# A change to a kernel

A Trainium2 kernel in Tile for eight cores. Each change is traced through the code before it is run; then its result is given, and at the end why.

## The inputs

From the reference program:

~~~python
D_MODEL = 1024
BATCH = 1
SEQ = 256
DEPTH = 1
SSM_EXPAND = 1
D_INNER = SSM_EXPAND * D_MODEL
SSM_HEAD_DIM = 64
SSM_HEADS = D_INNER // SSM_HEAD_DIM
SSM_GROUPS = 4
D_STATE = 128
CONV_K = 4
CONV_DIM = D_INNER + 2 * SSM_GROUPS * D_STATE
SSD_CHUNK = 128
DT_MIN = 1e-3
DT_MAX = 1e-1
NSA_HEAD_DIM = 64
NSA_HEADS = D_MODEL // NSA_HEAD_DIM
NSA_GROUPS = 4
NSA_REP = NSA_HEADS // NSA_GROUPS
NSA_WIDTH = NSA_HEADS * NSA_HEAD_DIM
NSA_KV_WIDTH = NSA_GROUPS * NSA_HEAD_DIM
CMP_BLOCK = 32
CMP_STRIDE = 16
CMP_HIDDEN = 2 * NSA_HEAD_DIM
SEL_BLOCK = 64
SEL_TOPN = 8
WINDOW = 256
Q_BLOCK = 64
N_EXPERTS = 32
TOP_K = 4
D_EXPERT = D_MODEL
SWIGLU_ALPHA = 1.702
SWIGLU_LIMIT = 7.0
NORM_EPS = 1e-5
IN_WIDTHS = (
    D_INNER,
    CONV_DIM,
    SSM_HEADS,
    NSA_WIDTH,
    NSA_KV_WIDTH, NSA_KV_WIDTH,
    NSA_KV_WIDTH, NSA_KV_WIDTH,
    NSA_KV_WIDTH, NSA_KV_WIDTH,
    3 * NSA_HEADS,
    2 * D_MODEL,
)
IN_DIM = int(sum(IN_WIDTHS))
~~~

The reference program's inputs, by name, type and shape, before any split over the cores:

~~~text
x: bfloat16 [1, 256, 1024]
mix_norm_w: bfloat16 [1, 1024]
w_in: bfloat16 [1, 1024, 7744]
conv_w: bfloat16 [1, 4, 2048]
conv_b: bfloat16 [1, 2048]
dt_bias: bfloat16 [1, 16]
a_log: bfloat16 [1, 16]
d_skip: bfloat16 [1, 16]
ssm_norm_w: bfloat16 [1, 1024]
cmp_pos_k: bfloat16 [1, 32, 64]
cmp_w1_k: bfloat16 [1, 2048, 128]
cmp_w2_k: bfloat16 [1, 128, 64]
cmp_pos_v: bfloat16 [1, 32, 64]
cmp_w1_v: bfloat16 [1, 2048, 128]
cmp_w2_v: bfloat16 [1, 128, 64]
w_branch_ssm: bfloat16 [1, 1024, 1024]
w_branch_nsa: bfloat16 [1, 1024, 1024]
w_out: bfloat16 [1, 1024, 1024]
ffn_norm_w: bfloat16 [1, 1024]
router_w: bfloat16 [1, 1024, 32]
router_b: bfloat16 [1, 32]
w_gate_up: bfloat16 [1, 32, 1024, 2048]
b_gate_up: bfloat16 [1, 32, 2048]
w_down: bfloat16 [1, 32, 1024, 1024]
b_down: bfloat16 [1, 32, 1024]
final_norm_w: bfloat16 [1024]
~~~

## The kernel

This version passes the check below.

~~~python
from contextlib import ExitStack
from concourse import mybir
import concourse.bass as bass
AF = mybir.ActivationFunctionType
ALU = mybir.AluOpType
AX = mybir.AxisListType
BF = mybir.dt.bfloat16
F32 = mybir.dt.float32
G8 = [list(range(8))]
EPS = 1e-5
NEG = -1e30
CAP = 64
NCH = 18
DEPTH_DMA = 3
def input_shard_spec():
    e = ("core_a", "core_b", "hbm")
    return {
        "w_gate_up": (None, e, None, None),
        "b_gate_up": (None, e, None),
        "w_down": (None, e, None, None),
        "b_down": (None, e, None),
    }
def kernel(tc, ins, outs):
    nc = tc.nc
    V, S, T, GP, SY = nc.vector, nc.scalar, nc.tensor, nc.gpsimd, nc.sync
    pid = nc.partition_id()
    grp = pid // 2
    ds = bass.ds
    def dep(a, b):
        tc.add_manual_dep(
            a.ins, b.ins.name,
            mybir.DependencyInfo(mybir.DependencyClass.Sync, mybir.DependencyReason.DATA),
            reason="prefetch depth",
        )
    def gather(dst, src):
        with tc.collective(replica_groups=G8, shared_outs=[dst], sems=1) as cc:
            (r,) = cc.sems
            inc = cc.remote_dma_broadcast_einops(dst, src, remote_sem=r, repeat="R p f -> S p R f")
            cc.wait_inc(r, inc, acquire=[dst])
    wp = tc.sbuf_pool(name="wch", bufs=NCH)
    sp = tc.sbuf_pool(name="perm", bufs=1)
    with wp as wpool, sp as pool, ExitStack() as mixst:
        def tl(shape, dt, name):
            return pool.tile(shape, dt, name=name)
        ptl = tl
        biasw = tl([128, 2048], BF, "biasw")
        bdn = tl([128, 1024], BF, "bdn")
        x2sb = tl([128, 2, 128], F32, "x2sb")
        cols = tl([128, 64], F32, "cols")
        fwrow = tl([128, 128], BF, "fwrow")
        ident = tl([128, 128], BF, "ident")
        selE = tl([128, 4, CAP], BF, "selE")
        heT = tl([128, 8, 4 * CAP], BF, "heT")
        CT = tl([128, 2, 256], BF, "CT")
        clT = tl([128, 256], BF, "clT")
        mhalf = tl([128, 2], F32, "mhalf")
        GP.memset(mhalf[:], -0.5)
        mix = mixst.enter_context(tc.sbuf_pool(name="mix", bufs=1))
        def tl(shape, dt, name):
            return mix.tile(shape, dt, name=name)
        x_sb = tl([128, 2, 1024], BF, "x_sb")
        SY.dma_start(out=x_sb[:], in_=ins["x"][0].rearrange("(a p) d -> p a d", p=128))
        w_in = ins["w_in"]
        def wcols(dst, off, n):
            return SY.dma_start(out=dst, in_=w_in[0, :, off].rearrange("(k p) c -> p k c", p=128))
        rows = tl([64, 128], BF, "rows")
        S.dma_start(out=rows[0:8, :], in_=ins["mix_norm_w"][0].rearrange("(k p) -> k p", p=128))
        S.dma_start(out=rows[8:16, :], in_=ins["ffn_norm_w"][0].rearrange("(k p) -> k p", p=128))
        for i, base in enumerate((0, 1024, 1536)):
            o = pid * 128 if i == 0 else grp * 128 + base
            GP.dma_start(out=rows[16 + 4 * i:20 + 4 * i, :], in_=ins["conv_w"][0, :, ds(o, 128)])
            GP.dma_start(out=rows[28 + i:29 + i, :], in_=ins["conv_b"][0:1, ds(o, 128)])
        S.dma_start(out=rows[31:47, :], in_=ins["cmp_pos_k"][0].rearrange("(j r) d -> j (r d)", r=2))
        S.dma_start(out=rows[47:63, :], in_=ins["cmp_pos_v"][0].rearrange("(j r) d -> j (r d)", r=2))
        wkvc = tl([128, 8, 128], BF, "wkvc")
        wksw = tl([128, 8, 128], BF, "wksw")
        wq = tl([128, 8, 128], BF, "wq")
        wtok = tl([128, 8, 264], BF, "wtok")
        wxs = tl([128, 8, 128], BF, "wxs")
        wB = tl([128, 8, 128], BF, "wB")
        wC = tl([128, 8, 128], BF, "wC")
        wmg = tl([128, 2, 8, 128], BF, "wmg")
        w1k = tl([128, 16, 128], BF, "w1k")
        w1v = tl([128, 16, 128], BF, "w1v")
        w2k = tl([128, 128], BF, "w2k")
        w2v = tl([128, 64], BF, "w2v")
        wbs = tl([128, 8, 128], BF, "wbs")
        wbn = tl([128, 8, 128], BF, "wbn")
        wo = tl([128, 8, 128], BF, "wo")
        KV = 4112
        wcols(wkvc[:, :, 0:64], ds(grp * 64 + KV, 64), 64)
        wcols(wkvc[:, :, 64:128], ds(grp * 64 + KV + 256, 64), 64)
        wcols(wq[:], ds(pid * 128 + 3088, 128), 128)
        wcols(wksw[:, :, 0:64], ds(grp * 64 + KV + 512, 64), 64)
        wcols(wksw[:, :, 64:128], ds(grp * 64 + KV + 1024, 64), 64)
        SY.dma_start(out=w1k[:], in_=ins["cmp_w1_k"][0].rearrange("(j p) c -> p j c", p=128))
        SY.dma_start(out=w1v[:], in_=ins["cmp_w1_v"][0].rearrange("(j p) c -> p j c", p=128))
        S.dma_start(out=w2k[:, 0:64], in_=ins["cmp_w2_k"][0])
        S.dma_start(out=w2k[:, 64:128], in_=ins["cmp_w2_k"][0])
        S.dma_start(out=w2v[:], in_=ins["cmp_w2_v"][0])
        wcols(wtok[:, :, 0:64], ds(grp * 64 + KV + 768, 64), 64)
        wcols(wtok[:, :, 64:128], ds(grp * 64 + KV + 1280, 64), 64)
        wcols(wtok[:, :, 128:130], ds(pid * 2 + 3072, 2), 2)
        wcols(wtok[:, :, 130:136], ds(pid * 6 + 5648, 6), 6)
        wcols(wtok[:, :, 136:264], ds(pid * 128, 128), 128)
        wcols(wxs[:], ds(pid * 128 + 1024, 128), 128)
        wcols(wB[:], ds(grp * 128 + 2048, 128), 128)
        wcols(wC[:], ds(grp * 128 + 2560, 128), 128)
        wcols(wmg[:, 0], ds(pid * 128 + 5696, 128), 128)
        wcols(wmg[:, 1], ds(pid * 128 + 6720, 128), 128)
        for t_, nm in ((wbs, "w_branch_ssm"), (wbn, "w_branch_nsa"), (wo, "w_out")):
            SY.dma_start(out=t_[:], in_=ins[nm][0, :, ds(pid * 128, 128)].rearrange("(k p) c -> p k c", p=128))
        bc = tl([128, 38], BF, "bc")
        GP.dma_start(out=bc[:, 0:2], in_=ins["dt_bias"][0:1, ds(pid * 2, 2)].partition_broadcast(128))
        GP.dma_start(out=bc[:, 2:4], in_=ins["a_log"][0:1, ds(pid * 2, 2)].partition_broadcast(128))
        GP.dma_start(out=bc[:, 4:6], in_=ins["d_skip"][0:1, ds(pid * 2, 2)].partition_broadcast(128))
        GP.dma_start(out=bc[:, 6:38], in_=ins["router_b"][0:1, :].partition_broadcast(128))
        nwrow = tl([128, 128], BF, "nwrow")
        GP.dma_start(out=nwrow[:], in_=ins["ssm_norm_w"][0:1, ds(pid * 128, 128)].partition_broadcast(128))
        GP.dma_start(
            out=fwrow[:],
            in_=ins["final_norm_w"][ds(pid * 128, 128)].rearrange("(o c) -> o c", o=1).partition_broadcast(128),
        )
        rw = tl([128, 32], BF, "rw")
        GP.dma_start(out=rw[:], in_=ins["router_w"][0, ds(pid * 128, 128), :])
        identf = tl([128, 128], F32, "identf")
        GP.memset(identf[:], 0.0)
        GP.affine_select(out=identf[:], in_=identf[:], compare_op=ALU.not_equal, fill=1.0, base=0,
                         pattern=[[-1, 128]], channel_multiplier=1)
        V.tensor_copy(ident[:], identf[:])
        triu = tl([128, 128], F32, "triu")
        GP.memset(triu[:], 1.0)
        GP.affine_select(out=triu[:], in_=triu[:], compare_op=ALU.is_ge, fill=0.0, base=0,
                         pattern=[[1, 128]], channel_multiplier=-1)
        mk = tl([128, 3, 128], BF, "mk")
        V.memset(mk[:, 1, :], 0.25)
        V.tensor_scalar(mk[:, 0, :], triu[:], 0.25, None, ALU.mult)
        V.tensor_copy(mk[:, 2, :], mk[:, 0, :])
        ustr = tl([128, 128], BF, "ustr")
        V.tensor_sub(ustr[:], triu[:], identf[:])
        onesf = tl([128, 128], F32, "onesf")
        V.memset(onesf[:], 1.0)
        onesb = tl([128, 128], BF, "onesb")
        V.memset(onesb[:], 1.0)
        maskb = tl([128, 3, 128], BF, "maskb")
        GP.memset(maskb[:], 0.0)
        for i in (0, 2):
            GP.affine_select(out=maskb[:, i, :], in_=maskb[:, i, :], compare_op=ALU.is_ge, fill=NEG, base=0,
                             pattern=[[-1, 128]], channel_multiplier=1)
        maskc = tl([128, 2, 16], BF, "maskc")
        GP.memset(maskc[:], 0.0)
        for lt in range(2):
            GP.affine_select(out=maskc[:, lt, :], in_=maskc[:, lt, :], compare_op=ALU.is_ge, fill=NEG,
                             base=128 * lt - 31, pattern=[[-16, 16]], channel_multiplier=1)
        GP.memset(maskc[:, :, 15:16], NEG)
        zt = tl([128, 256], BF, "zt")
        V.memset(zt[:], 0.0)
        iota = tl([128, CAP], F32, "iota")
        GP.iota(iota[:], pattern=[[1, CAP]], base=-1000, channel_multiplier=0,
                allow_small_or_imprecise_dtypes=True)
        GP.memset(selE[:], 0.0)
        GP.affine_select(out=selE[:], in_=selE[:], compare_op=ALU.not_equal, fill=1.0, base=0,
                         pattern=[[-1, 4], [0, CAP]], channel_multiplier=1)
        GP.memset(biasw[:], 0.0)
        GP.dma_start(out=biasw[0:4, :], in_=ins["b_gate_up"][0])
        GP.memset(bdn[:], 0.0)
        GP.dma_start(out=bdn[0:4, :], in_=ins["b_down"][0])
        hist = []
        wgt = []
        def load_chunk(src):
            t = wpool.tile([128, 2048], BF, name="wchunk", tag="wchunk")
            return t
        def load_expert(e):
            res = []
            for m in range(8):
                t = wpool.tile([128, 8, 256], BF, name="wchunk", tag="wchunk")
                d = SY.dma_start(out=t[:], in_=ins["w_gate_up"][0, e, :, m * 256:(m + 1) * 256].rearrange(
                    "(k p) c -> p k c", p=128))
                if len(hist) >= DEPTH_DMA:
                    dep(d, hist[-DEPTH_DMA])
                hist.append(d)
                res.append(t)
            for m in range(4):
                t = wpool.tile([128, 2, 1024], BF, name="wchunk", tag="wchunk")
                d = SY.dma_start(out=t[:], in_=ins["w_down"][0, e, m * 256:(m + 1) * 256, :].rearrange(
                    "(k p) c -> p k c", p=128))
                dep(d, hist[-DEPTH_DMA])
                hist.append(d)
                res.append(t)
            wgt.append(res)
        x2af = tl([128, 8, 194], F32, "x2af")
        x2all = x2af[:].bitcast(BF)
        ffnown = tl([128, 1], F32, "ffnown")
        pp = tc.psum_pool(name="ps", bufs=1)
        ap_ = tc.sbuf_pool(name="tmp", bufs=2)
        with pp as psum, ap_ as tmp:
            def pj(shape, dt=F32):
                return psum.tile(shape, dt, name="pj", tag="pj", bufs=3)
            def ptr(shape, dt=BF):
                return psum.tile(shape, dt, name="ptr", tag="ptr", bufs=2)
            def pS(shape):
                return psum.tile(shape, F32, name="pS", tag="pS", bufs=2)
            ct = ptr([128, 64])
            T.transpose(ct[:, 0:63], rows[0:63, :], ident[0:63, 0:63])
            V.tensor_copy(cols[:, 0:63], ct[:, 0:63])
            V.tensor_copy(ffnown[:], cols[:, ds(pid + 8, 1)])
            posT = tl([128, 32], BF, "posT")
            V.tensor_copy(posT[:], cols[:, 31:63])
            ssx = tl([128, 2], F32, "ssx")
            junk = tl([128, 1024], BF, "junk")
            rx = tl([128, 2], F32, "rx")
            hs = tl([128, 2, 1024], BF, "hs")
            hT = tl([128, 8, 256], BF, "hT")
            for a in range(2):
                S.activation(junk[:], x_sb[:, a, :], AF.Square, accum_out=ssx[:, a:a + 1])
                V.tensor_scalar(rx[:, a:a + 1], ssx[:, a:a + 1], 1.0 / 1024, EPS, ALU.mult, ALU.add)
                GP.tensor_tensor(rx[:, a:a + 1], rx[:, a:a + 1], mhalf[:, 0:1], ALU.pow)
                V.tensor_scalar(hs[:, a, :], x_sb[:, a, :], rx[:, a:a + 1], None, ALU.mult)
                tp = ptr([128, 8, 128])
                for k in range(8):
                    T.transpose(tp[:, k, :], hs[:, a, k * 128:(k + 1) * 128], ident[:])
                V.tensor_tensor(hT[:, :, a * 128:(a + 1) * 128], tp[:],
                                cols[:, 0:8].unsqueeze(2).to_broadcast([128, 8, 128]), ALU.mult)
            def chan(w):
                ps = pj([128, 256])
                for k in range(8):
                    T.matmul(ps[:], lhsT=w[:, k, :], rhs=hT[:, k, :], start=(k == 0), stop=(k == 7))
                return ps
            kcT = []
            ps = chan(wkvc)
            for i in range(2):
                t = tl([128, 256], BF, f"kc{i}")
                V.tensor_copy(t[0:64, :], ps[64 * i:64 * i + 64, :])
                S.copy(t[64:128, 0:255], ps[64 * i:64 * i + 64, 1:256])
                kcT.append(t)
            ps = chan(wq)
            qTz = tl([128, 2, 256], BF, "qTz")
            GP.memset(qTz[:], 0.0)
            S.copy(qTz[0:64, 0, :], ps[0:64, :])
            S.copy(qTz[64:128, 1, :], ps[64:128, :])
            kT = []
            ps = chan(wksw)
            for i in range(2):
                t = tl([128, 256], BF, f"kT{i}")
                V.tensor_copy(t[0:64, :], ps[64 * i:64 * i + 64, :])
                S.copy(t[64:128, :], ps[64 * i:64 * i + 64, :])
                kT.append(t)
            vtok = tl([128, 2, 128], BF, "vtok")
            dtr = tl([128, 2, 2], F32, "dtr")
            gat = tl([128, 2, 6], F32, "gat")
            z2 = tl([128, 2, 128], F32, "z2")
            bcf = tl([128, 38], F32, "bcf")
            V.tensor_copy(bcf[:], bc[:])
            for a in range(2):
                ps = pj([128, 264])
                for k in range(8):
                    T.matmul(ps[:], lhsT=hT[:, k, a * 128:(a + 1) * 128], rhs=wtok[:, k, :],
                             start=(k == 0), stop=(k == 7))
                V.tensor_tensor(dtr[:, a, :], ps[:, 128:130], bcf[:, 0:2], ALU.add)
                S.copy(vtok[:, a, :], ps[:, 0:128])
                th = tmp.tile([128, 134], F32, name="th")
                S.activation(th[:], ps[:, 130:264], AF.Tanh, scale=0.5)
                V.tensor_scalar(gat[:, a, :], th[:, 0:6], 0.5, 0.5, ALU.mult, ALU.add)
                V.scalar_tensor_tensor(z2[:, a, :], th[:, 6:134], 1.0, ps[:, 136:264], ALU.add, ALU.mult)
            xT = []
            for i, w in enumerate((wxs, wB, wC)):
                ps = chan(w)
                u = tl([128, 256], F32, f"u{i}")
                cw = 16 + 4 * i
                V.tensor_scalar(u[:], ps[:], cols[:, cw + 3:cw + 4], cols[:, 28 + i:29 + i], ALU.mult, ALU.add)
                for sft in (1, 2, 3):
                    V.scalar_tensor_tensor(u[:, sft:256], ps[:, 0:256 - sft], cols[:, cw + 3 - sft:cw + 4 - sft],
                                           u[:, sft:256], ALU.mult, ALU.add)
                th = tmp.tile([128, 256], F32, name="thc")
                S.activation(th[:], u[:], AF.Tanh, scale=0.5)
                t = tl([128, 256], BF, f"xT{i}")
                V.scalar_tensor_tensor(t[:], th[:], 1.0, u[:], ALU.add, ALU.mult)
                xT.append(t)
            xsT, BT, CT_ = xT
            mg = []
            for i in range(2):
                ps = chan(wmg[:, i])
                t = tl([128, 256], F32, f"mg{i}")
                S.activation(t[:], ps[:], AF.Tanh, scale=0.5)
                mg.append(t)
            ab = tl([128, 4], F32, "ab")
            na = tl([128, 2], F32, "na")
            S.activation(na[:], bcf[:, 2:4], AF.Exp)
            t1 = tl([128, 4], F32, "t1")
            dt = tl([128, 2, 2], F32, "dt")
            dt2 = dt[:].rearrange("p a h -> p (a h)")
            dtr2 = dtr[:].rearrange("p a h -> p (a h)")
            S.activation(ab[:], dtr2, AF.Abs)
            S.activation(t1[:], ab[:], AF.Exp, scale=-1.0)
            S.activation(t1[:], t1[:], AF.Ln, bias=1.0)
            V.scalar_tensor_tensor(dt2, dtr2, 0.0, t1[:], ALU.max, ALU.add)
            adt = tl([128, 2, 2], F32, "adt")
            V.scalar_tensor_tensor(adt[:], dt[:], -1.0, na[:].unsqueeze(1).to_broadcast([128, 2, 2]),
                                   ALU.mult, ALU.mult)
            pc = pj([128, 2, 2])
            T.matmul(pc[:, 0, :], lhsT=triu[:], rhs=adt[:, 0, :], start=True, stop=True)
            T.matmul(pc[:, 1, :], lhsT=triu[:], rhs=adt[:, 1, :], start=True, stop=False)
            T.matmul(pc[:, 1, :], lhsT=onesf[:], rhs=adt[:, 0, :], start=False, stop=True)
            csc = tl([128, 2, 2], F32, "csc")
            V.tensor_copy(csc[:], pc[:])
            adtb = tl([128, 2, 2, 128], F32, "adtb")
            V.tensor_copy(adtb[:], adt[:].unsqueeze(3).to_broadcast([128, 2, 2, 128]))
            sc = pj([128, 3, 128])
            T.matmul(sc[:, 0:2, :], lhsT=BT[:, 0:128], rhs=CT_[:, 0:256], start=True, stop=True)
            T.matmul(sc[:, 2, :], lhsT=BT[:, 128:256], rhs=CT_[:, 128:256], start=True, stop=True)
            CBm = tl([128, 3, 128], BF, "CBm")
            V.tensor_tensor(CBm[:], sc[:], mk[:], ALU.mult)
            tp = ptr([128, 2, 128])
            for a in range(2):
                T.transpose(tp[:, a, :], xsT[:, a * 128:(a + 1) * 128], ident[:])
            xst = tl([128, 2, 128], BF, "xst")
            V.tensor_copy(xst[:], tp[:])
            xc = tl([128, 2, 128], BF, "xc")
            for a in range(2):
                for h in range(2):
                    V.tensor_scalar(xc[:, a, h * 64:h * 64 + 64], xst[:, a, h * 64:h * 64 + 64],
                                    dt[:, a, h:h + 1], 0.5, ALU.mult, ALU.mult)
            Ms = []
            for h in range(2):
                pb = pj([128, 256])
                T.matmul(pb[:, 0:128], lhsT=adtb[:, 0, h, :], rhs=triu[:], start=True, stop=True)
                T.matmul(pb[:, 128:256], lhsT=adtb[:, 0, h, :], rhs=onesf[:], start=True, stop=False)
                T.matmul(pb[:, 128:256], lhsT=adtb[:, 1, h, :], rhs=triu[:], start=False, stop=True)
                dd = tmp.tile([128, 3, 128], F32, name="dd")
                V.tensor_scalar(dd[:, 0:2, :].rearrange("p a b -> p (a b)"), pb[:], csc[:, 0, h:h + 1], 0.0,
                                ALU.subtract, ALU.min)
                V.tensor_scalar(dd[:, 2, :], pb[:, 128:256], csc[:, 1, h:h + 1], 0.0, ALU.subtract, ALU.min)
                de = tmp.tile([128, 3, 128], BF, name="de")
                S.activation(de[:], dd[:], AF.Exp)
                M = tl([128, 3, 128], BF, f"M{h}")
                V.tensor_tensor(M[:], de[:], CBm[:], ALU.mult)
                Ms.append(M)
            yp = pj([128, 2, 128])
            for h in range(2):
                c0, c1 = h * 64, h * 64 + 64
                T.matmul(yp[:, 0, c0:c1], lhsT=Ms[h][:, 0, :], rhs=xc[:, 0, c0:c1], start=True, stop=True)
                T.matmul(yp[:, 1, c0:c1], lhsT=Ms[h][:, 1, :], rhs=xc[:, 0, c0:c1], start=True, stop=False)
                T.matmul(yp[:, 1, c0:c1], lhsT=Ms[h][:, 2, :], rhs=xc[:, 1, c0:c1], start=False, stop=True)
            dsk = tl([128, 2], F32, "dsk")
            V.tensor_scalar(dsk[:], bcf[:, 4:6], 0.5, None, ALU.mult)
            yy = tl([128, 2, 128], F32, "yy")
            for h in range(2):
                c0, c1 = h * 64, h * 64 + 64
                V.scalar_tensor_tensor(yy[:, :, c0:c1], xst[:, :, c0:c1], dsk[:, h:h + 1], yp[:, :, c0:c1],
                                       ALU.mult, ALU.add)
            V.tensor_tensor(yy[:], yy[:], z2[:], ALU.mult)
            ssq = tl([128, 2], F32, "ssq")
            for a in range(2):
                S.activation(junk[:, 0:128], yy[:, a, :], AF.Square, scale=0.5, accum_out=ssq[:, a:a + 1])
            ssall = tl([128, 8, 2], F32, "ssall")
            gather(ssall[:], ssq[:])
            rs = tl([128, 2], F32, "rs")
            ss2 = tl([128, 2, 2], F32, "ss2")
            V.tensor_copy(ss2[:], ssall[:, ds(grp * 2, 2), :])
            V.tensor_tensor(rs[:], ss2[:, 0, :], ss2[:, 1, :], ALU.add)
            V.tensor_scalar(rs[:], rs[:], 1.0 / 256, EPS, ALU.mult, ALU.add)
            GP.tensor_tensor(rs[:], rs[:], mhalf[:], ALU.pow)
            V.tensor_scalar(rs[:], rs[:], 0.5, None, ALU.mult)
            yn = tl([128, 2, 128], BF, "yn")
            ysend = tl([128, 2, 256], BF, "ysend")
            tp = ptr([128, 2, 128])
            for a in range(2):
                V.scalar_tensor_tensor(yn[:, a, :], yy[:, a, :], rs[:, a:a + 1], nwrow[:], ALU.mult, ALU.mult)
                T.transpose(tp[:, a, :], yn[:, a, :], ident[:])
            V.tensor_copy(ysend[:, 0, :].rearrange("p (a t) -> p a t", a=2), tp[:])
            hp = pj([128, 2, 16])
            for i, w1 in enumerate((w1k, w1v)):
                for j in range(16):
                    T.matmul(hp[:, i, 0:15], lhsT=w1[:, j, :], rhs=kcT[i][:, 2 * j:2 * j + 225:16],
                             start=(j == 0), stop=(j == 15))
                for j in range(16):
                    T.matmul(hp[:, i, 15:16], lhsT=w1[:, j, :], rhs=posT[:, i * 16 + j:i * 16 + j + 1],
                             start=(j == 0), stop=(j == 15))
            hb = tl([128, 2, 1], F32, "hb")
            V.tensor_copy(hb[:], hp[:, :, 15:16])
            uu = tl([128, 2, 16], F32, "uu")
            V.memset(uu[:], 0.0)
            V.tensor_tensor(uu[:, :, 0:15], hp[:, :, 0:15], hb[:].to_broadcast([128, 2, 15]), ALU.add)
            u2 = tl([128, 2, 16], F32, "u2")
            V.tensor_tensor(u2[:], uu[:], uu[:], ALU.mult)
            V.tensor_scalar(u2[:], u2[:], 0.044715, 1.0, ALU.mult, ALU.add)
            V.tensor_tensor(u2[:], u2[:], uu[:], ALU.mult)
            S.activation(u2[:], u2[:], AF.Tanh, scale=0.7978845608028654)
            gl = tl([128, 2, 16], BF, "gl")
            V.scalar_tensor_tensor(gl[:], u2[:], 1.0, uu[:], ALU.add, ALU.mult)
            pk = pj([128, 128])
            T.matmul(pk[:, 0:16], lhsT=w2k[:], rhs=gl[:, 0, :],
                     start=True, stop=True)
            T.matmul(pk[0:16, 64:128], lhsT=gl[:, 1, :], rhs=w2v[:], start=True, stop=True)
            kcc = tl([128, 16], BF, "kcc")
            V.tensor_scalar(kcc[:], pk[:, 0:16], 0.5, None, ALU.mult)
            vc = tl([128, 64], BF, "vc")
            V.memset(vc[:], 0.0)
            V.tensor_scalar(vc[0:16, :], pk[0:16, 64:128], 0.5, None, ALU.mult)
            op = psum.tile([128, 2, 128], F32, name="op", tag="op")
            T.matmul(op[:].rearrange("p a d -> p (a d)"), lhsT=zt[:, 0:128], rhs=zt[:], start=True, stop=False)
            for b in range(2):
                for h in range(2):
                    sps = pS([128, 3, 128])
                    T.matmul(sps[:].rearrange("p a d -> p (a d)"), lhsT=ident[:],
                             rhs=maskb[:].rearrange("p a d -> p (a d)"), start=True, stop=False)
                    T.matmul(sps[:, 0, :], lhsT=qTz[:, h, 0:128], rhs=kT[b][:, 0:128], start=False, stop=False)
                    T.matmul(sps[:, 1:3, :], lhsT=qTz[:, h, 128:256], rhs=kT[b][:, 0:256], start=False, stop=True)
                    m3 = tmp.tile([128, 3], F32, name="m3")
                    V.tensor_reduce(m3[:], sps[:], AX.X, ALU.max)
                    V.tensor_tensor(m3[:, 1:2], m3[:, 1:2], m3[:, 2:3], ALU.max)
                    nm = tmp.tile([128, 2], F32, name="nm")
                    V.tensor_scalar(nm[:], m3[:, 0:2], -0.125, None, ALU.mult)
                    P = tmp.tile([128, 3, 128], BF, name="P")
                    den = tmp.tile([128, 2], F32, name="den")
                    S.activation(P[:, 0, :], sps[:, 0, :], AF.Exp, bias=nm[:, 0:1], scale=0.125,
                                 accum_out=den[:, 0:1])
                    S.activation(P[:, 1:3, :], sps[:, 1:3, :], AF.Exp, bias=nm[:, 1:2], scale=0.125,
                                 accum_out=den[:, 1:2])
                    rd = tmp.tile([128, 2], F32, name="rd")
                    V.reciprocal(rd[:], den[:])
                    V.tensor_tensor(rd[:], rd[:], gat[:, :, 3 * h + 1 + b], ALU.mult)
                    V.tensor_scalar(P[:, 0, :], P[:, 0, :], rd[:, 0:1], None, ALU.mult)
                    V.tensor_scalar(P[:, 1:3, :], P[:, 1:3, :], rd[:, 1:2], None, ALU.mult)
                    tp = ptr([128, 3, 128])
                    for i in range(3):
                        T.transpose(tp[:, i, :], P[:, i, :], ident[:])
                    PT = tmp.tile([128, 3, 128], BF, name="PT")
                    V.tensor_copy(PT[:], tp[:])
                    c0, c1 = h * 64, h * 64 + 64
                    v0, v1 = b * 64, b * 64 + 64
                    T.matmul(op[:, 0, c0:c1], lhsT=PT[:, 0, :], rhs=vtok[:, 0, v0:v1], start=False, stop=False)
                    T.matmul(op[:, 1, c0:c1], lhsT=PT[:, 1, :], rhs=vtok[:, 0, v0:v1], start=False, stop=False)
                    T.matmul(op[:, 1, c0:c1], lhsT=PT[:, 2, :], rhs=vtok[:, 1, v0:v1], start=False, stop=False)
            PcT = tl([128, 4, 128], BF, "PcT")
            GP.memset(PcT[:], 0.0)
            pct = ptr([16, 4, 128])
            for h in range(2):
                sps = pS([128, 2, 16])
                T.matmul(sps[:], lhsT=ident[:], rhs=maskc[:], start=True, stop=False)
                for lt in range(2):
                    T.matmul(sps[:, lt, :], lhsT=qTz[:, h, lt * 128:lt * 128 + 128], rhs=kcc[:],
                             start=False, stop=(lt == 1))
                m2 = tmp.tile([128, 2], F32, name="m2")
                V.tensor_reduce(m2[:], sps[:], AX.X, ALU.max)
                V.tensor_scalar(m2[:], m2[:], -1e29, None, ALU.max)
                sd = tmp.tile([128, 2, 16], F32, name="sd")
                V.tensor_tensor(sd[:], sps[:], m2[:].unsqueeze(2).to_broadcast([128, 2, 16]), ALU.subtract)
                S.activation(sd[:], sd[:], AF.Exp, scale=0.125)
                d2 = tmp.tile([128, 2], F32, name="d2")
                V.tensor_reduce(d2[:], sd[:], AX.X, ALU.add)
                V.tensor_scalar(d2[:], d2[:], 1e-30, None, ALU.max)
                V.reciprocal(d2[:], d2[:])
                V.tensor_tensor(d2[:], d2[:], gat[:, :, 3 * h], ALU.mult)
                Pc = tmp.tile([128, 2, 16], BF, name="Pc")
                V.tensor_tensor(Pc[:], sd[:], d2[:].unsqueeze(2).to_broadcast([128, 2, 16]), ALU.mult)
                for lt in range(2):
                    T.transpose(pct[:, 2 * h + lt, :], Pc[:, lt, :], ident[:])
            V.tensor_copy(PcT[0:16], pct[:])
            for h in range(2):
                for lt in range(2):
                    T.matmul(op[:, lt, h * 64:h * 64 + 64], lhsT=PcT[:, 2 * h + lt, :], rhs=vc[:],
                             start=False, stop=(h == 1 and lt == 1))
            on = tl([128, 2, 128], BF, "on")
            S.copy(on[:], op[:])
            tp = ptr([128, 2, 128])
            for a in range(2):
                T.transpose(tp[:, a, :], on[:, a, :], ident[:])
            V.tensor_copy(ysend[:, 1, :].rearrange("p (a t) -> p a t", a=2), tp[:])
            for e in range(2):
                load_expert(e)
            yall = tl([128, 8, 512], BF, "yall")
            gather(yall[:], ysend[:].rearrange("p a t -> p (a t)"))
            mt = []
            for i, w in enumerate((wbs, wbn)):
                ps = pj([128, 256])
                for k in range(8):
                    T.matmul(ps[:], lhsT=w[:, k, :], rhs=yall[:, k, i * 256:i * 256 + 256],
                             start=(k == 0), stop=(k == 7))
                t = tl([128, 256], F32, f"mt{i}")
                V.scalar_tensor_tensor(t[:], mg[i][:], 1.0, ps[:], ALU.add, ALU.mult)
                mt.append(t)
            msend = tl([128, 256], BF, "msend")
            V.tensor_tensor(msend[:], mt[0][:], mt[1][:], ALU.add)
            mall = tl([128, 8, 256], BF, "mall")
            gather(mall[:], msend[:])
            ps = pj([128, 2, 128])
            for a in range(2):
                for k in range(8):
                    T.matmul(ps[:, a, :], lhsT=mall[:, k, a * 128:(a + 1) * 128], rhs=wo[:, k, :],
                             start=(k == 0), stop=(k == 7))
            xown = tl([128, 2, 128], F32, "xown")
            V.tensor_copy(xown[:], x_sb[:, :, ds(pid * 128, 128)])
            V.scalar_tensor_tensor(x2sb[:], ps[:], 0.5, xown[:], ALU.mult, ALU.add)
            payf = tl([128, 2, 97], F32, "payf")
            pay = payf[:].bitcast(BF)
            V.tensor_copy(pay[:, :, 0:128], x2sb[:])
            for a in range(2):
                S.activation(junk[:, 0:128], x2sb[:, a, :], AF.Square, accum_out=payf[:, a, 96:97])
            px = pj([128, 2, 128])
            for a in range(2):
                T.transpose(px[:, a, :], x2sb[:, a, :], identf[:])
            x2wT = tl([128, 2, 128], F32, "x2wT")
            V.tensor_scalar(x2wT[:], px[:], ffnown[:], None, ALU.mult)
            rwf = tl([128, 32], F32, "rwf")
            V.tensor_copy(rwf[:], rw[:])
            pl = pj([128, 2, 32])
            for a in range(2):
                T.matmul(pl[:, a, :], lhsT=x2wT[:, a, :], rhs=rwf[:], start=True, stop=True)
            V.tensor_copy(payf[:, :, 64:96], pl[:])
            gather(x2af[:], payf[:].rearrange("p a f -> p (a f)"))
            lg = tl([128, 2, 33], F32, "lg")
            lv = x2af[:].rearrange("p r (a f) -> p a f r", a=2)[:, :, 64:97, :]
            V.tensor_reduce(lg[:], lv, AX.X, ALU.add)
            r2 = tl([128, 2], F32, "r2")
            V.tensor_scalar(r2[:], lg[:, :, 32], 1.0 / 1024, EPS, ALU.mult, ALU.add)
            GP.tensor_tensor(r2[:], r2[:], mhalf[:], ALU.pow)
            lgn = tl([128, 2, 32], F32, "lgn")
            mx = tl([128, 2, 8], F32, "mx")
            msk = tl([128, 2, 32], F32, "msk")
            ex = tl([128, 2, 32], F32, "ex")
            nmx = tl([128, 2], F32, "nmx")
            for a in range(2):
                V.scalar_tensor_tensor(lgn[:, a, :], lg[:, a, 0:32], r2[:, a:a + 1], bcf[:, 6:38], ALU.mult, ALU.add)
                V.max(out=mx[:, a, :], in_=lgn[:, a, :])
                V.tensor_scalar(msk[:, a, :], lgn[:, a, :], mx[:, a, 3:4], None, ALU.is_ge)
            V.tensor_scalar(nmx[:], mx[:, :, 0], -1.0, None, ALU.mult)
            for a in range(2):
                S.activation(ex[:, a, :], lgn[:, a, :], AF.Exp, bias=nmx[:, a:a + 1])
            V.tensor_tensor(ex[:], ex[:], msk[:], ALU.mult)
            rden = tl([128, 2], F32, "rden")
            V.tensor_reduce(rden[:], ex[:], AX.X, ALU.add)
            V.reciprocal(rden[:], rden[:])
            ml = tl([128, 2, 4], BF, "ml")
            V.tensor_copy(ml[:], msk[:, :, ds(pid * 4, 4)])
            cl = tl([128, 2, 4], F32, "cl")
            V.tensor_copy(cl[:], ex[:, :, ds(pid * 4, 4)])
            V.tensor_tensor(cl[:], cl[:], rden[:].unsqueeze(2).to_broadcast([128, 2, 4]), ALU.mult)
            clb = tl([128, 2, 4], BF, "clb")
            V.tensor_copy(clb[:], cl[:])
            V.tensor_scalar(cl[:], cl[:], 0.5, None, ALU.mult)
            po = pj([128, 2, 4])
            T.matmul(po[:, 0, :], lhsT=ustr[:], rhs=ml[:, 0, :], start=True, stop=True)
            T.matmul(po[:, 1, :], lhsT=ustr[:], rhs=ml[:, 1, :], start=True, stop=False)
            T.matmul(po[:, 1, :], lhsT=onesb[:], rhs=ml[:, 0, :], start=False, stop=True)
            tpos = tl([128, 2, 4], F32, "tpos")
            V.scalar_tensor_tensor(tpos[:], ml[:], -1000.0, po[:], ALU.mult, ALU.add)
            Gm = tl([128, 2, 4 * CAP], BF, "Gm")
            Cb = tl([128, 2, 4 * CAP], BF, "Cb")
            for a in range(2):
                for e in range(4):
                    V.tensor_scalar(Gm[:, a, e * CAP:(e + 1) * CAP], iota[:], tpos[:, a, e:e + 1], r2[:, a:a + 1],
                                    ALU.is_equal, ALU.mult)
            for a in range(2):
                for e in range(4):
                    V.tensor_scalar(Cb[:, a, e * CAP:(e + 1) * CAP], iota[:], tpos[:, a, e:e + 1], cl[:, a, e:e + 1],
                                    ALU.is_equal, ALU.mult)
            for k in range(8):
                ps = pj([128, 4 * CAP])
                for a in range(2):
                    T.matmul(ps[:], lhsT=x2all[:, k, a * 194:a * 194 + 128], rhs=Gm[:, a, :],
                             start=(a == 0), stop=(a == 1))
                if k % 2 == 0:
                    V.tensor_scalar(heT[:, k, :], ps[:], cols[:, 8 + k:9 + k], None, ALU.mult)
                else:
                    S.activation(heT[:, k, :], ps[:], AF.Copy, scale=cols[:, 8 + k:9 + k])
            for pr in range(2):
                tp = ptr([128, 2, 128])
                for a in range(2):
                    T.transpose(tp[:, a, :], Cb[:, a, pr * 128:pr * 128 + 128], ident[:])
                V.tensor_copy(CT[:, pr, :].rearrange("p (a t) -> p a t", a=2), tp[:])
            GP.memset(clT[:], 0.0)
            tp = ptr([4, 2, 128])
            for a in range(2):
                T.transpose(tp[:, a, :], clb[:, a, :], ident[:])
            V.tensor_copy(clT[0:4, :].rearrange("p (a t) -> p a t", a=2), tp[:])
        for e in range(2, 4):
            load_expert(e)
        mixst.close()
        moe = mixst.enter_context(tc.sbuf_pool(name="moe", bufs=1, reuse_waits="tile"))
        def tl(shape, dt, name):
            return moe.tile(shape, dt, name=name)
        mp = tc.psum_pool(name="mps", bufs=1)
        tp2 = tc.sbuf_pool(name="tmp2", bufs=2, reuse_waits="tile")
        part = tl([128, 8, 256], BF, "part")
        recv = tl([128, 8, 256], BF, "recv")
        with mp as psum, tp2 as tmp:
            acc = psum.tile([128, 2, 1024], F32, name="acc", tag="acc")
            for a in range(2):
                for hf in range(2):
                    T.matmul(acc[:, a, hf * 512:hf * 512 + 512], lhsT=clT[:, a * 128:a * 128 + 128],
                             rhs=bdn[:, hf * 512:hf * 512 + 512], start=True, stop=False)
            for e in range(4):
                w = wgt[e]
                o = 64 * (e % 2)
                if e % 2 == 0:
                    yps = psum.tile([128, 2, 512], F32, name="yps", tag="yps")
                    ysb = tmp.tile([128, 1024], BF, name="ysb")
                gps = psum.tile([128, 8, CAP], F32, name="gps", tag="gps")
                ups = psum.tile([128, 8, CAP], F32, name="ups", tag="ups")
                aT = tmp.tile([128, 8, CAP], BF, name="aT")
                for m in range(8):
                    for par, dst in ((0, gps), (1, ups)):
                        T.matmul(dst[:, m, :], lhsT=biasw[:, 256 * m + par:256 * m + 256:2], rhs=selE[:, e, :],
                                 start=True, stop=False)
                        for k in range(8):
                            T.matmul(dst[:, m, :], lhsT=w[m][:, k, par:256:2], rhs=heT[:, k, e * CAP:(e + 1) * CAP],
                                     start=False, stop=(k == 7))
                    if m % 4 == 3:
                        q = slice(m - 3, m + 1)
                        glu = tmp.tile([128, 4, CAP], BF, name="glu")
                        V.tensor_scalar(glu[:], gps[:, q, :], 7.0, None, ALU.min)
                        th = tmp.tile([128, 4, CAP], BF, name="thm")
                        S.activation(th[:], glu[:], AF.Tanh, scale=0.851)
                        upc = tmp.tile([128, 4, CAP], BF, name="upc")
                        V.tensor_scalar(upc[:], ups[:, q, :], 7.0, -7.0, ALU.min, ALU.max)
                        V.scalar_tensor_tensor(upc[:], upc[:], 1.0, glu[:], ALU.add, ALU.mult)
                        V.scalar_tensor_tensor(aT[:, q, :], th[:], 1.0, upc[:], ALU.add, ALU.mult)
                for m in range(8):
                    for hf in range(2):
                        T.matmul(yps[o:o + 64, hf, :], lhsT=aT[:, m, :],
                                 rhs=w[8 + m // 2][:, m % 2, hf * 512:hf * 512 + 512],
                                 start=(m == 0), stop=(m == 7))
                V.tensor_copy(ysb[o:o + 64, 0:512], yps[o:o + 64, 0, :])
                S.copy(ysb[o:o + 64, 512:1024], yps[o:o + 64, 1, :])
                if e % 2 == 1:
                    pr = e // 2
                    for a in range(2):
                        for hf in range(2):
                            T.matmul(acc[:, a, hf * 512:hf * 512 + 512], lhsT=CT[:, pr, a * 128:a * 128 + 128],
                                     rhs=ysb[:, hf * 512:hf * 512 + 512], start=False, stop=(pr == 1))
            V.tensor_copy(part[:, :, 0:128], acc[:, 0, :].rearrange("p (s c) -> p s c", s=8))
            S.copy(part[:, :, 128:256], acc[:, 1, :].rearrange("p (s c) -> p s c", s=8))
            with tc.collective(replica_groups=G8, shared_outs=[recv[:]], sems=1) as cc:
                (r,) = cc.sems
                inc = cc.remote_dma_broadcast_einops(recv[:], part[:], remote_sem=r, rearrange="R p S f -> S p R f")
                cc.wait_inc(r, inc, acquire=[recv[:]])
            fp = psum.tile([128, 256], F32, name="fp", tag="gps")
            for k in range(8):
                T.matmul(fp[:], lhsT=ident[:], rhs=recv[:, k, :], start=(k == 0), stop=(k == 7))
            x3 = tl([128, 2, 128], F32, "x3")
            V.tensor_tensor(x3[:], fp[:].rearrange("p (a c) -> p a c", a=2), x2sb[:], ALU.add)
            pay2f = tl([128, 2, 65], F32, "pay2f")
            pay2 = pay2f[:].bitcast(BF)
            jk = tl([128, 128], BF, "jk")
            for a in range(2):
                S.activation(jk[:], x3[:, a, :], AF.Square, accum_out=pay2f[:, a, 64:65])
            V.tensor_tensor(pay2[:, :, 0:128], x3[:], fwrow[:].unsqueeze(1).to_broadcast([128, 2, 128]), ALU.mult)
            xaf = tl([128, 8, 130], F32, "xaf")
            xall = xaf[:].bitcast(BF)
            gather(xaf[:], pay2f[:].rearrange("p a f -> p (a f)"))
            fs = tl([128, 2], F32, "fs")
            fv = xaf[:].rearrange("p r (a f) -> p a f r", a=2)[:, :, 64, :]
            V.tensor_reduce(fs[:], fv, AX.X, ALU.add)
            V.tensor_scalar(fs[:], fs[:], 1.0 / 1024, EPS, ALU.mult, ALU.add)
            GP.tensor_tensor(fs[:], fs[:], mhalf[:], ALU.pow)
            ob = tl([128, 2, 8, 128], BF, "ob")
            V.tensor_scalar(ob[:, 0], xall[:, :, 0:128], fs[:, 0:1], None, ALU.mult)
            S.activation(ob[:, 1], xall[:, :, 130:258], AF.Copy, scale=fs[:, 1:2])
            od = outs[0][0].rearrange("(a p) d -> a p d", p=128)
            SY.dma_start(out=od[0], in_=ob[:, 0].rearrange("p r c -> p (r c)"))
            S.dma_start(out=od[1], in_=ob[:, 1].rearrange("p r c -> p (r c)"))
~~~

## The check

Each version is built for the chip and then run in the instruction-level simulator with its race detector on. The run must end, and the outputs must be finite and agree with the reference within bounds. A version can fail by a data race, a semaphore race, a deadlock, NaN or inf, wrong values, a read of memory that it has not written, or a refusal by the build. The simulator fills memory that was never written with NaN and refuses most reads of bytes that still belong to an earlier tile. Tile gives a tile its slot at its first write; tiles of one tag take their slots in the order in which the code first writes them, while other ready work may be reordered; a deadlock over slots is found when the kernel is built.

## Change 1, to the kernel above

~~~diff
--- before.py
+++ after.py
@@ -10,7 +10,7 @@
 EPS = 1e-5
 NEG = -1e30
 CAP = 64
-NCH = 18
+NCH = 31
 DEPTH_DMA = 3
 def input_shard_spec():
     e = ("core_a", "core_b", "hbm")
@@ -58,7 +58,9 @@
         mix = mixst.enter_context(tc.sbuf_pool(name="mix", bufs=1))
         def tl(shape, dt, name):
             return mix.tile(shape, dt, name=name)
-        x_sb = tl([128, 2, 1024], BF, "x_sb")
+        def tg(shape, dt, name, tag):
+            return mix.tile(shape, dt, name=name, tag=tag)
+        x_sb = tg([128, 2, 1024], BF, "x_sb", "tA")
         SY.dma_start(out=x_sb[:], in_=ins["x"][0].rearrange("(a p) d -> p a d", p=128))
         w_in = ins["w_in"]
         def wcols(dst, off, n):
@@ -72,25 +74,28 @@
             GP.dma_start(out=rows[28 + i:29 + i, :], in_=ins["conv_b"][0:1, ds(o, 128)])
         S.dma_start(out=rows[31:47, :], in_=ins["cmp_pos_k"][0].rearrange("(j r) d -> j (r d)", r=2))
         S.dma_start(out=rows[47:63, :], in_=ins["cmp_pos_v"][0].rearrange("(j r) d -> j (r d)", r=2))
-        wkvc = tl([128, 8, 128], BF, "wkvc")
-        wksw = tl([128, 8, 128], BF, "wksw")
-        wq = tl([128, 8, 128], BF, "wq")
-        wtok = tl([128, 8, 264], BF, "wtok")
-        wxs = tl([128, 8, 128], BF, "wxs")
-        wB = tl([128, 8, 128], BF, "wB")
-        wC = tl([128, 8, 128], BF, "wC")
-        wmg = tl([128, 2, 8, 128], BF, "wmg")
-        w1k = tl([128, 16, 128], BF, "w1k")
-        w1v = tl([128, 16, 128], BF, "w1v")
+        def slot(shape):
+            return wpool.tile(shape, BF, name="wchunk", tag="wchunk")
+        kvw = slot([128, 2, 8, 128])
+        wkvc, wksw = kvw[:, 0], kvw[:, 1]
+        qxw = slot([128, 2, 8, 128])
+        wq, wxs = qxw[:, 0], qxw[:, 1]
+        w1k = slot([128, 16, 128])
+        w1v = slot([128, 16, 128])
+        wtok = slot([128, 8, 256])
+        bcw = slot([128, 2, 8, 128])
+        wB, wC = bcw[:, 0], bcw[:, 1]
+        wmg = slot([128, 2, 8, 128])
+        wb2 = slot([128, 2, 8, 128])
+        wbs, wbn = wb2[:, 0], wb2[:, 1]
+        wo = slot([128, 8, 128])
+        wdg = tl([128, 8, 8], BF, "wdg")
         w2k = tl([128, 128], BF, "w2k")
         w2v = tl([128, 64], BF, "w2v")
-        wbs = tl([128, 8, 128], BF, "wbs")
-        wbn = tl([128, 8, 128], BF, "wbn")
-        wo = tl([128, 8, 128], BF, "wo")
         KV = 4112
         wcols(wkvc[:, :, 0:64], ds(grp * 64 + KV, 64), 64)
         wcols(wkvc[:, :, 64:128], ds(grp * 64 + KV + 256, 64), 64)
-        wcols(wq[:], ds(pid * 128 + 3088, 128), 128)
+        wcols(wq, ds(pid * 128 + 3088, 128), 128)
         wcols(wksw[:, :, 0:64], ds(grp * 64 + KV + 512, 64), 64)
         wcols(wksw[:, :, 64:128], ds(grp * 64 + KV + 1024, 64), 64)
         SY.dma_start(out=w1k[:], in_=ins["cmp_w1_k"][0].rearrange("(j p) c -> p j c", p=128))
@@ -100,16 +105,16 @@
         S.dma_start(out=w2v[:], in_=ins["cmp_w2_v"][0])
         wcols(wtok[:, :, 0:64], ds(grp * 64 + KV + 768, 64), 64)
         wcols(wtok[:, :, 64:128], ds(grp * 64 + KV + 1280, 64), 64)
-        wcols(wtok[:, :, 128:130], ds(pid * 2 + 3072, 2), 2)
-        wcols(wtok[:, :, 130:136], ds(pid * 6 + 5648, 6), 6)
-        wcols(wtok[:, :, 136:264], ds(pid * 128, 128), 128)
-        wcols(wxs[:], ds(pid * 128 + 1024, 128), 128)
-        wcols(wB[:], ds(grp * 128 + 2048, 128), 128)
-        wcols(wC[:], ds(grp * 128 + 2560, 128), 128)
+        wcols(wdg[:, :, 0:2], ds(pid * 2 + 3072, 2), 2)
+        wcols(wdg[:, :, 2:8], ds(pid * 6 + 5648, 6), 6)
+        wcols(wtok[:, :, 128:256], ds(pid * 128, 128), 128)
+        wcols(wxs, ds(pid * 128 + 1024, 128), 128)
+        wcols(wB, ds(grp * 128 + 2048, 128), 128)
+        wcols(wC, ds(grp * 128 + 2560, 128), 128)
         wcols(wmg[:, 0], ds(pid * 128 + 5696, 128), 128)
         wcols(wmg[:, 1], ds(pid * 128 + 6720, 128), 128)
-        for t_, nm in ((wbs, "w_branch_ssm"), (wbn, "w_branch_nsa"), (wo, "w_out")):
-            SY.dma_start(out=t_[:], in_=ins[nm][0, :, ds(pid * 128, 128)].rearrange("(k p) c -> p k c", p=128))
+        for t_, nm in ((wbs, "w_branch_ssm"), (wbn, "w_branch_nsa"), (wo[:], "w_out")):
+            SY.dma_start(out=t_, in_=ins[nm][0, :, ds(pid * 128, 128)].rearrange("(k p) c -> p k c", p=128))
         bc = tl([128, 38], BF, "bc")
         GP.dma_start(out=bc[:, 0:2], in_=ins["dt_bias"][0:1, ds(pid * 2, 2)].partition_broadcast(128))
         GP.dma_start(out=bc[:, 2:4], in_=ins["a_log"][0:1, ds(pid * 2, 2)].partition_broadcast(128))
@@ -209,8 +214,9 @@
             ssx = tl([128, 2], F32, "ssx")
             junk = tl([128, 1024], BF, "junk")
             rx = tl([128, 2], F32, "rx")
-            hs = tl([128, 2, 1024], BF, "hs")
-            hT = tl([128, 8, 256], BF, "hT")
+            hhT = tg([128, 2, 2048], BF, "hhT", "tB")
+            hs = hhT[:, 0].rearrange("p (a d) -> p a d", a=2)
+            hT = hhT[:, 1].rearrange("p (k t) -> p k t", k=8)
             for a in range(2):
                 S.activation(junk[:], x_sb[:, a, :], AF.Square, accum_out=ssx[:, a:a + 1])
                 V.tensor_scalar(rx[:, a:a + 1], ssx[:, a:a + 1], 1.0 / 1024, EPS, ALU.mult, ALU.add)
@@ -226,6 +232,8 @@
                 for k in range(8):
                     T.matmul(ps[:], lhsT=w[:, k, :], rhs=hT[:, k, :], start=(k == 0), stop=(k == 7))
                 return ps
+            xown = tl([128, 2, 128], F32, "xown")
+            V.tensor_copy(xown[:], x_sb[:, :, ds(pid * 128, 128)])
             kcT = []
             ps = chan(wkvc)
             for i in range(2):
@@ -251,17 +259,24 @@
             z2 = tl([128, 2, 128], F32, "z2")
             bcf = tl([128, 38], F32, "bcf")
             V.tensor_copy(bcf[:], bc[:])
-            for a in range(2):
-                ps = pj([128, 264])
+            pdg = pj([128, 2, 8])
+            for a in range(2):
+                for k in range(8):
+                    T.matmul(pdg[:, a, :], lhsT=hT[:, k, a * 128:(a + 1) * 128], rhs=wdg[:, k, :],
+                             start=(k == 0), stop=(k == 7))
+            V.tensor_tensor(dtr[:], pdg[:, :, 0:2], bcf[:, 0:2].unsqueeze(1).to_broadcast([128, 2, 2]), ALU.add)
+            thg = tl([128, 2, 6], F32, "thg")
+            S.activation(thg[:], pdg[:, :, 2:8], AF.Tanh, scale=0.5)
+            V.tensor_scalar(gat[:], thg[:], 0.5, 0.5, ALU.mult, ALU.add)
+            for a in range(2):
+                ps = pj([128, 256])
                 for k in range(8):
                     T.matmul(ps[:], lhsT=hT[:, k, a * 128:(a + 1) * 128], rhs=wtok[:, k, :],
                              start=(k == 0), stop=(k == 7))
-                V.tensor_tensor(dtr[:, a, :], ps[:, 128:130], bcf[:, 0:2], ALU.add)
                 S.copy(vtok[:, a, :], ps[:, 0:128])
-                th = tmp.tile([128, 134], F32, name="th")
-                S.activation(th[:], ps[:, 130:264], AF.Tanh, scale=0.5)
-                V.tensor_scalar(gat[:, a, :], th[:, 0:6], 0.5, 0.5, ALU.mult, ALU.add)
-                V.scalar_tensor_tensor(z2[:, a, :], th[:, 6:134], 1.0, ps[:, 136:264], ALU.add, ALU.mult)
+                th = tmp.tile([128, 128], F32, name="th")
+                S.activation(th[:], ps[:, 128:256], AF.Tanh, scale=0.5)
+                V.scalar_tensor_tensor(z2[:, a, :], th[:], 1.0, ps[:, 128:256], ALU.add, ALU.mult)
             xT = []
             for i, w in enumerate((wxs, wB, wC)):
                 ps = chan(w)
@@ -469,7 +484,7 @@
             V.tensor_copy(ysend[:, 1, :].rearrange("p (a t) -> p a t", a=2), tp[:])
             for e in range(2):
                 load_expert(e)
-            yall = tl([128, 8, 512], BF, "yall")
+            yall = tg([128, 8, 512], BF, "yall", "tB")
             gather(yall[:], ysend[:].rearrange("p a t -> p (a t)"))
             mt = []
             for i, w in enumerate((wbs, wbn)):
@@ -482,15 +497,13 @@
                 mt.append(t)
             msend = tl([128, 256], BF, "msend")
             V.tensor_tensor(msend[:], mt[0][:], mt[1][:], ALU.add)
-            mall = tl([128, 8, 256], BF, "mall")
+            mall = tg([128, 8, 256], BF, "mall", "tA")
             gather(mall[:], msend[:])
             ps = pj([128, 2, 128])
             for a in range(2):
                 for k in range(8):
                     T.matmul(ps[:, a, :], lhsT=mall[:, k, a * 128:(a + 1) * 128], rhs=wo[:, k, :],
                              start=(k == 0), stop=(k == 7))
-            xown = tl([128, 2, 128], F32, "xown")
-            V.tensor_copy(xown[:], x_sb[:, :, ds(pid * 128, 128)])
             V.scalar_tensor_tensor(x2sb[:], ps[:], 0.5, xown[:], ALU.mult, ALU.add)
             payf = tl([128, 2, 97], F32, "payf")
             pay = payf[:].bitcast(BF)
~~~

### Trace

1. The diff, hunk by hunk.
- `NCH` 18 to 31: tag `wchunk`, 4096 B per slot.
- `tg` helper; `x_sb` goes under tag `tA`.
- Twelve `mix` weights become nine `wchunk` tiles (`kvw`, `qxw`, `w1k`, `w1v`, `wtok`, `bcw`, `wmg`, `wb2`, `wo`); `wtok` shrinks to 256 columns; new `wdg` [128,8,8].
- DMA destinations follow these names.
- `hs` and `hT` become halves of `hhT`, tag `tB`.
- `xown` and its copy move up.
- New `pdg` PSUM tile on tag `pj`, new `thg`; the token projection drops to 256 columns.
- `yall` goes under `tB`, `mall` under `tA`; the old `xown` copy is removed.

2. Shapes of the packed tiles. `kvw` is 2·8·128·2 = 4096 B; `w1k` 16·128·2 = 4096; `wtok` 8·256·2 = 4096; `wo` is 2048 in a 4096 slot; an expert chunk is 8·256·2 = 4096. `wkvc = kvw[:, 0]` is a [128,8,128] view, so `w[:, k, :]` in `chan` gives [128,128] as before. `wo[:]` is passed in the DMA loop, and `wbs`, `wbn` are already views. Every new name has a load: `wkvc` two halves, `wksw` two halves, `wq`, `wxs`, `wB`, `wC`, both `wmg` halves, `wbs`, `wbn`, `wo`. `wtok` gets 0:64, 64:128, 128:256, which is all 256 columns. `wdg` gets 0:2 and 2:8. No column is left unwritten.

3. Space, in bytes per partition, sizes rounded to 32.
- `perm`: 4096+2048+1024+3·256+512+4096+1024+512+32 = 14,112.
- `wch`: 31·4096 = 126,976.
- `mix`, early constants and small weights from `tA` through `iota`: 9,696. Adding `x2af` 6208, `ffnown`, `posT`, `ssx`, `junk` 2048, `rx` gives 18,112. `tB` 8192 and `xown` 1024 give 27,328. `kc`, `qTz`, `kT`, `vtok`, `dtr`, `gat`, `z2`, `bcf`, `thg` give 32,256. `u`, `xT`, `mg` give 38,912. The dt group, `adtb`, `CBm`, `xst`, `xc`, `M` give 44,480. `dsk` through `on` give 49,152. `mt`, `msend`, `payf`, `x2wT` and the router tiles give 55,008; `Gm` and `Cb` give 57,056.
- `tmp`: (512+1024+1536+768+64+768+64+768+32+128+32+64)·2 = 11,520.
The total is 14,112+126,976+57,056+11,520 = 209,664. The Trainium skill's SBUF page gives about 208 KiB usable. About 3,200 B remain. The MoE phase replaces `mix` and `tmp` by about 18,300 + 9,216, far less. It fits, narrowly.

4. Can the `wchunk` slots deadlock? First writes run `kvw`, `qxw`, (`wksw` again in `kvw`), `w1k`, `w1v`, `wtok`, (`wxs` in `qxw`), `bcw`, `wmg`, `wb2`, `wo`: slots 1 to 9, and no expert tile can be written before them. Experts 0 and 1 need 24: the first 22 take the free slots, the last two need two releases. `kvw` is last read by `chan(wksw)` and `qxw` by `chan(wxs)`; neither depends on an expert load. Expert 2's first seven loads need the other seven mix weights, the latest being `wo`, read after the `mall` gather, which depends on no expert. The remaining 17 loads (57 − 31 − 9) need releases of the oldest expert chunks. Expert 0's matmuls need its 12 chunks only, all in the first 22, so they proceed and release 12; expert 1 then releases the remaining five. The last trip, expert 3's `w_down`, waits for expert 1's chunk 4, whose reader comes earlier in the chain. `dep(d, hist[-DEPTH_DMA])` points backwards only. No cycle.

5. Can `mall` land on a live `x_sb`? `tA` has one buffer; both are 4096 B. Readers of `x_sb` are the `AF.Square` pass, the `hs` scaling and the moved `V.tensor_copy(xown[:], x_sb[:, :, ds(pid * 128, 128)])`. All stand before `mall`, and none reads anything from the gather. The old late copy is removed. `xown` is a separate 1024 B tile held until `x2sb`. The local order is a Tile slot dependency.

6. The remote side: peers write into `yall` and `mall` of this core. Does a fast peer reach `hhT` while this core's `chan(wmg[:, 1])` still reads `hT`? `shared_outs=[dst]` declares the local tile as an output of the collective, and peers wait for its ready signal; as an access to `yall` that signal takes the slot only after `hhT` is released. The same call already uses `recv`, which lies in memory taken over from `mix` in the MoE phase. The release needs the projections only, which do not wait on any gather, so no cross-core cycle arises. This is the riskiest new access; the collective's declared output covers it.

7. `hhT`: `hs` is bytes 0 to 4095, `hT` 4096 to 8191, disjoint. For a=0 `hs[:, 0, :]` is written, transposed in eight blocks to `tp`, and scaled into `hT[:, :, 0:128]`; a=1 fills 128:256. All of `hT` is written before `chan`. `yall` is 8·512·2 = 8192, equal to `hhT`, and is fully filled by eight senders of 512 columns.

8. `pdg` is [128,2,8] F32, 64 B in one bank. Tag `pj` stays at 3 buffers, `ptr` 2, `pS` 2, `op` 1: eight banks. Accumulation: a=0 runs k=0..7 with start at 0 and stop at 7, then a=1 starts. The second start clears bits over the bank but not data, which the Trainium skill's PSUM page states, and group a=0 is complete by then. No partial sum is lost. VectorE reads 0:2 and ScalarE reads 2:8 from the same bank; Tile orders same-bank pairs of engines within a tensor.

9. Operands. `dtr` = `pdg[:, :, 0:2]` + `bcf[:, 0:2]` broadcast to [128,2,2]: one PSUM input, and `bcf` is copied just above. `thg` is [128,2,6] from 2:8, and `gat` is 0.5·tanh+0.5 on the same six columns: gate order unchanged. `z2` takes `th` (128 columns) and `ps[:, 128:256]`, where the z weights now sit; `vtok` keeps 0:128. The old offset 136 is gone from every reader. The result is the same arithmetic.

10. `xown` reads `x_sb` after its load and before any overwrite; its neighbours on VectorE touch other tiles. No explicit wait left with the removed block.

11. Weighing. No fault has appeared. The slot chain moves forward, the two aliased tags have their last readers before the new writer, and columns are remapped consistently. What remains is the space margin of about 3 KiB, where an unlisted reservation could make the build refuse, and the remote writes into reused slots, closed by `shared_outs`. The forecast is a pass.

Verdict before the run: it passes the check (chance of passing: 84 in 100).

### Result

The version passed the check.

## Why change 1 passed

A near version was refused by the build:

~~~text
ValueError: Not enough space for pool "tmp" with 11.25 kb per partition, max_allocated=0 in MemoryType.SB. There was 10.34375 kb per partition left
Pool allocated at kernel.py:225
~~~

From that version to this one:

~~~diff
--- before.py
+++ after.py
@@ -11,5 +11,5 @@
 NEG = -1e30
 CAP = 64
-NCH = 32
+NCH = 31
 DEPTH_DMA = 3
 def input_shard_spec():
~~~

The easiest place to break was SBUF space. `NCH = 31` adds thirteen `wchunk` slots of 4096 B. They fit because the large `mix` weights moved into that ring, and because `x_sb`/`mall` share "tA" and `hhT`/`yall` share "tB".

At `NCH = 32` the build refused pool "tmp": it needs 11.25 kb (11,520 B) and 10.34375 kb (10,592 B) were left, 928 B short. The two versions differ only in `NCH`. One slot fewer gives back 4096 B, so 14,688 B are left, 3,168 B more than "tmp" needs. The space rule comes from the message; the SBUF page's figure of about 208 KiB roughly agrees with it.

The other risks close in the code:
- Ring: 57 tiles are written into 31 slots, so 26 need a release. Nine come from mixer weights whose readers need no waiting expert load, and seventeen from experts 0 and 1, whose matmuls do not depend on those loads.
- "tA": the copy into `xown` now stands before `mall`, so `x_sb` has no later reader.
- Remote pushes into `yall` and `mall`: each gather declares its destination in `shared_outs=[dst]`, and `acquire=[dst]` holds later local readers.

On a chip. No chip run of this version is shown, and a pass in the simulator leaves that open.

The trace in hindsight. The forecast was right. Step 3 decided it. Its 11,520 B for `tmp` equals the message's 11.25 kb, and its spare of about 3,200 B is close to the 3,168 B that the message implies, so the doubt about an unlisted reservation is settled: none is large enough to make the build refuse.

Step 1 is false in "Twelve `mix` weights become nine": thirteen moved (`wkvc`, `wksw`, `wq`, `wtok`, `wxs`, `wB`, `wC`, `wmg`, `w1k`, `w1v`, `wbs`, `wbn`, `wo`).

Step 4's counts (57, 22, seven, 17) hold on recount. Step 6's claim that the ready signal takes the slot only after `hhT` is released rests on collective code that is not printed. The pass supports it in the simulator only.

To carry over. When a change enlarges a shared tile ring and moves other tiles into it, add up every pool open at the same time in bytes, and count which earlier tiles must release the slots that later loads take.
